# A change to a kernel

A Trainium2 kernel in raw Bass. Each change is traced through the code before it is run; then its result is given, and at the end why.

## The inputs

From the reference program:

~~~python
D_MODEL = 1024
BATCH = 1
SEQ = 1024
DEPTH = 1
HEAD_DIM = 64
ATTN_HEADS = 8
ATTN_KV_HEADS = 2
ATTN_GROUP = ATTN_HEADS // ATTN_KV_HEADS
RET_HEADS = 8
ATTN_WIDTH = ATTN_HEADS * HEAD_DIM
KV_WIDTH = ATTN_KV_HEADS * HEAD_DIM
RET_WIDTH = RET_HEADS * HEAD_DIM
MIX_WIDTH = ATTN_WIDTH + RET_WIDTH
IN_PROJ = ATTN_WIDTH + 2 * KV_WIDTH + 4 * RET_WIDTH
WINDOW = 128
BLOCK = 128
RET_CHUNK = 128
ROPE_THETA = 10000.0
D_FF = -(-8 * D_MODEL // (3 * 256)) * 256
EPS = 1e-6
NEG_INF = -1e30
DIL_GROUPS = ((128, 1), (512, 4), (2048, 16))
N_GROUPS = 3
HEADS_PER_GROUP = 4
N_ATTN_HEADS = N_GROUPS * HEADS_PER_GROUP
ATTN_W = N_ATTN_HEADS * HEAD_DIM
ATTN_OUT_W = HEADS_PER_GROUP * HEAD_DIM
BLK = 128
SGU_CHUNK = 128
SGU_GROUPS = 4
SGU_W = 512
SGU_GROUP_W = SGU_W // SGU_GROUPS
N_BRANCH = 2
IN_W = 3 * ATTN_W + 2 * SGU_W + N_BRANCH * D_MODEL
MEM_LEN = 256
MEM_HEADS = 4
MEM_HEAD_DIM = 128
MEM_W = MEM_HEADS * MEM_HEAD_DIM
D_FF_2 = -(-8 * D_MODEL // (3 * 256)) * 256
def setup_inputs(seed=0):
    out = dict(first_inputs(seed))
    for name, value in second_inputs(seed + 1).items():
        if name != "x":
            out[name + "_2"] = value
    return out
def setup_inputs(seed=0):
    import zlib
    import numpy as np
    out = dict(_drawn_inputs(seed))
    spreads = {}
    factors = {'q_norm_w': 8.0,
     'k_norm_w': 8.0,
     'attn_sink': 8.0,
     'ret_norm_w': 6.138,
     'ffn_norm_w': 3.774,
     'g_mix_2': 6.577,
     'b_gate_2': 4.126,
     'g_sgu_2': 8.0,
     'g_cross_2': 8.0,
     'g_mem_2': 8.0,
     'g_ffn_2': 13.162}
    for name, (base, spread) in spreads.items():
        noise = np.random.default_rng([zlib.crc32(name.encode()), seed]).standard_normal(out[name].shape)
        drawn = base * np.exp(spread * noise) if base else spread * noise
        out[name] = __import__('jax').numpy.asarray(drawn.astype(out[name].dtype))
    for name, factor in factors.items():
        out[name] = (out[name] * factor).astype(out[name].dtype)
    return out
~~~

## The kernel

This version passes the check below. Parts that the changes do not touch are left out, as marked.

~~~python
from contextlib import ExitStack
import numpy as np
import concourse.bass as bass
from concourse import mybir
F32 = mybir.dt.float32
F32R = mybir.dt.float32r
ACT = mybir.ActivationFunctionType
ALU = mybir.AluOpType
AX = mybir.AxisListType
P = 128
S = 1024
D = 1024
KT = D // P
HALF = 512
# ... lines 15 to 27 left out
U_US = U_VS + 4
# ... lines 29 to 35 left out
WO2_AT = [U_WO2 + t for t in (0, 1, 2, 3, 5, 7, 9, 11)]
# ... lines 37 to 59 left out
    done, slot, place, freed, after = {}, {}, {}, [], []
# ... lines 61 to 63 left out
        free = [freed[slot[k]] for k in slot if place[k] == at and k != key]
# ... lines 65 to 89 left out
DONE, SLOT, PLACE, AFTER, N_DONE = ffn_tables()
# ... lines 91 to 124 left out
OPERAND = {"P1": "B11", "P2": "B21", "P3": "B22", "P4": "T4", "P5": "T1", "P6": "T2", "P7": "T3"}
PART = {"B11": 0, "B21": 1, "B22": 2, "T1": 3, "T2": 4, "T3": 5, "T4": 6}
LAST_PART = {(0, 0): ("T2", "B11"), (0, 1): ("T4", "T3"), (1, 0): ("B21", "T1"), (1, 1): (None, "B22")}
# ... lines 128 to 134 left out
V_N1, V_F1, V_GMIX, V_GCROSS, V_GMEM, V_GFFN, V_GFIN = (8 * i for i in range(7))
V_BGATE = 56
V_QN, V_KN = 72, 73
# ... lines 138 to 143 left out
NKEEP = 136
# ... lines 145 to 185 left out
    def __init__(self, sem, n=0):
        self.sem, self.n, self.reg, self.per = sem, n, None, 0
# ... lines 188 to 198 left out
    uses, seen = [], [0] * 6
# ... lines 200 to 210 left out
def program(nc, xT, memT, ws, vec, cst, rope, bias, wsp, bsg, outT):
    ctx = ExitStack()
    uses = stage_bank_uses()
    def sem(name):
        return ctx.enter_context(nc.semaphore(name))
    with ctx:
# ... lines 217 to 228 left out
        CST = sb(ctx, "CST", [P, NKEEP])
        sb(ctx, "as_the_weights", [P, 32])
        ACC = sb(ctx, "ACC", [P, 2, HALF])
        SQ = sb(ctx, "SQ", [P, 2, HALF])
        XX = sb(ctx, "XX", [P, 2048])
        STAT = sb(ctx, "STAT", [P, 96])
        with ExitStack() as st:
            RK = sb(st, "RK", [P, 4, S])
            RV = sb(st, "RV", [P, NB, 512])
            RQ = sb(st, "RQ", [P, 4, S])
# ... lines 239 to 248 left out
        with ExitStack() as st:
# ... lines 250 to 252 left out
            BST = sb(st, "BST", [P, NB, 4, 64])
            TST = sb(st, "TST", [P, 4, 64])
            DB = sb(st, "DB", [P, 2, 2, P])
# ... lines 256 to 259 left out
            H = sb(st, "H", [P, KT, S])
# ... lines 261 to 273 left out
        with ExitStack() as st:
# ... lines 275 to 277 left out
            VS = sb(st, "VS", [P, NB, 512])
            QKV = [(sb(st, f"QG{b}", [P, 2, S]), sb(st, f"KG{b}", [P, 2, S]), sb(st, f"VG{b}", [P, NB, 2 * P]))
# ... lines 280 to 306 left out
        PS = ctx.enter_context(nc.psum_tensor("PS", [P, 8, HALF], F32))
        SB, OB, MB = 4, 6, 7
        IDENT, ONES = CST[:, 0:P], CST[:, P:NKEEP]
        def v(col, n=1):
            return VEC[:, col:col + n]
        def half(h):
            return slice(h * HALF, (h + 1) * HALF)
        def blk(b, n=1):
            return slice(b * P, (b + n) * P)
# ... lines 316 to 318 left out
        h_out, y_out = map(sem, ("h_out", "y_out"))
        x_part = [sem(f"x_part{q}") for q in range(4)]
        raw_in = [sem("raw_in0"), sem("raw_in1")]
        hi_split, unit_split = map(sem, ("hi_split", "unit_split"))
        full = [sem(f"bank{b}_full") for b in range(6)]
# ... lines 324 to 330 stand in the diff
        turned, pt_ready, pv_done, o_out = map(sem, ("turned", "pt_ready", "pv_done", "o_out"))
        act_step, dve_step = map(sem, ("act_step", "dve_step"))
        vec_ready, blocks_in = map(sem, ("vec_ready", "blocks_in"))
        r_tab_d, r_tab_a = map(sem, ("r_tab_d", "r_tab_a"))
        r_turned, r_kz, r_kv, r_state, r_qx, r_in, r_si, r_out, r_copied = map(sem, (
# ... lines 336 to 339 left out
        prod, w_sum, w_high, w_high0, w_low = map(sem, ("prod", "w_sum", "w_high", "w_high0", "w_low"))
# ... lines 341 to 355 left out
        vm_turned, vm_copied, final = map(sem, ("vm_turned", "vm_copied", "final"))
        block = ctx.enter_context(nc.Block())
        XS_N1, XS_Y1, XS_F1, XS_GMIX, XS_MG, XS_CR, XS_YC, XS_F2 = 0, 16, 32, 48, 64, 80, 96, 104
# ... lines 359 to 370 left out
        FST = QS[:, 0, half(1)].rearrange("p (a j d) -> p a j d", a=2, j=4)
# ... lines 372 to 401 left out
        def r_kv_bank(t):
            return OB + t % 2 if t < 7 else 2
# ... lines 404 to 410 stand in the diff
        KIND2 = "qqkkvv" * 3 + "ssss" + "uuuu" + "gg"
# ... lines 412 to 507 left out
        def plain_input(kt, h):
            return (BXH[:, kt], BXL[:, kt]) if h and kt < 4 else (XH[:, kt, half(h)], XL[:, kt, half(h)])
        def scaled_input(kt, h):
            return SC[:, kt % 4, 2 * (kt // 4) + h]
# ... lines 512 to 514 left out
        def _(sp):
# ... lines 516 to 540 left out
            def ffn(f, u0):
                for kind, b, q in LOADS:
                    if kind in ("down", "last"):
# ... lines 544 to 549 left out
                        else:
                            u += 4 * (q in ("A21", "A22", "again"))
                            c += P * (q in ("A12", "A22", "again"))
                            src, parts = ws[u:u + 4, :, c:c + P], 4
# ... lines 554 to 574 left out
            for u in range(U_WO2, U_CO):
                sp.wait_ge(unit_split, 2 * u - 2)
                sp.dma_start(WRAW[:, u % 2], ws[WS_MID[u] + N_FFN]).then_inc(raw_in[u % 2], 16)
            with sp.Fori(U_CO // 2, U_FFN2 // 2) as i:
                for j in range(2):
# ... lines 580 to 587 stand in the diff
        def _(pool):
# ... lines 589 to 626 left out
            def plain(f, b, u0):
                for q in QUARTERS:
# ... lines 629 to 634 left out
                    if b == 0:
                        pool.tensor_tensor(WHS[:, s % 4], weight(s), ONES[:, 0:1].to_broadcast((P, HALF)),
                                           ALU.mult).then_inc(w_high0, 1)
                        pool.wait_ge(w_high0, 4 * f + s + 1)
# ... lines 639 to 644 stand in the diff
                raw_loaded(pool, f, "fast", b, "A22")
# ... lines 646 to 693 left out
            def ffn(f, u0):
                for n, (kind, b, name) in enumerate(SEQ):
# ... lines 696 to 703 left out
                    else:
                        for q in range(4):
                            s = SLOT["last", b, q]
                            pool.wait_ge(w_high, (N_SLOT - 4) * f + s - 3)
# ... lines 708 to 714 stand in the diff
            for j in range(2):
                pool.wait_ge(raw_in[j], 16 * i + 16)
                for q in range(2):
                    c = slice(512 * q, 512 * q + 512)
                    pool.wait_ge(prod, DONE["last", LAST, 9 + 4 * j + 2 * q])
                    pool.tensor_tensor(WH[:, j, c], WRAW[:, j, c], ONES[:, 0:1].to_broadcast((P, 512)), ALU.mult).then_inc(hi_split, 1)
                    pool.wait_ge(hi_split, 4 * i + 2 * j + q + 1)
                    pool.tensor_tensor(WL[:, j, c], WRAW[:, j, c], WH[:, j, c].bitcast(F32), ALU.subtract).then_inc(unit_split, 1)
            with pool.Fori(i + 1, U_FFN2 // 2) as i:
# ... lines 724 to 729 stand in the diff
            def products(bank, j, kts, rh, rl, wcol=0, cols=HALF, hook=None, split=None):
                for n, kt in enumerate(kts):
# ... lines 732 to 741 left out
            def unit_half(u, h, hook=None):
                j = u % 2
                bank = 2 * j + h
                pe.wait_ge(free[bank], uses[u][bank])
                products(bank, j, range(KT), lambda kt: XH[:, kt, half(h)], lambda kt: XL[:, kt, half(h)], hook=hook,
                         split=None if h else 2 * u + 2)
            def first_units(u0, xs, between=None):
                for h in range(2):
# ... lines 750 to 754 left out
                    for m in range(KT + lag):
                        for u, kt in ((u0, m), (u0 + 1, m - lag)):
# ... lines 757 to 765 left out
                            pe.wait_ge(x_high, xs + 8 * h + kt + 1)
                            pe.matmul(PS[:, bank], WH[:, j, w], XH[:, kt, half(h)], start=(kt == 0), stop=False)
                            pe.matmul(PS[:, bank], WL[:, j, w], XH[:, kt, half(h)], start=False, stop=False)
                            pe.wait_ge(x_split, xs + 8 * h + kt + 1)
                            last = pe.matmul(PS[:, bank], WH[:, j, w], XL[:, kt, half(h)], start=False, stop=(kt == KT - 1))
# ... lines 771 to 806 stand in the diff
                k0, nk = window(b)
# ... lines 808 to 1014 left out
            def ffn(f, u0, xs, k):
                split = N_SLOT * f
                BEGIN = "P1", "P5", "P2"
                def three(bank, at, c, xh, xl, start, stop, on=False):
                    w = slice(c, c + P)
                    pe.matmul(PS[:, bank], WHS[:, at, w], xh, start=start and not on, stop=False, skip_group_check=on)
                    pe.matmul(PS[:, bank], WHS[:, at, w], xl, start=False, stop=False, skip_group_check=on)
# ... lines 1022 to 1039 stand in the diff
                            for m in range(2):
                                s = SLOT["plain", b, QUARTERS[m] if kt < 4 else QUARTERS[3 - m]]
                                bank = first + 2 * m + h
                                w = blk(kt % 4)
# ... lines 1044 to 1053 stand in the diff
                                    last.then_inc(prod, 1)
                def fast(b, name):
# ... lines 1056 to 1073 left out
                    for kt in range(4):
                        if b == 2 and name in ("P5", "P7", "P6", "P4"):
                            pe.wait_ge(t_split, 16 * f + 4 * kt + {"P5": 1, "P7": 2, "P6": 3, "P4": 4}[name])
                        xh, xl = fast_input(name, kt)
                        last = three(bank, PLACE[key], kt * P, xh, xl, kt == 0, kt == 3, name not in BEGIN)
                    last.then_inc(prod, 1)
                def down(i, name):
                    key = "down", i, name
                    low = part(OPERAND[name])
# ... lines 1083 to 1092 left out
                def last_outputs():
                    pe.wait_ge(hid_low, N_HID * (f + 1) - 1)
                    pe.wait_ge(hid_made, 44 * (f + 1))
                    for o in range(16):
# ... lines 1097 to 1101 left out
                            pe.wait_ge(hid_low, N_HID * (f + 1))
                        pe.wait_ge(w_low, split + SLOT[key] + 1)
# ... lines 1104 to 1117 stand in the diff
                    elif kind == "fast":
                        fast(b, name)
                    elif kind == "down":
# ... lines 1121 to 1169 left out
            def through_mb(k, n):
# ... lines 1171 to 1185 left out
                if item[0] == "v":
                    u = U_G[item[1]] + 4 + item[2]
                    src = [ACC[:, item[3], blk(c)] for c in range(4)]
# ... lines 1189 to 1191 left out
                else:
# ... lines 1193 to 1195 left out
                    src = [ACC[:, h, blk(c)] for c in range(4)]
                pe.wait_ge(m_free, nm.n)
                for c in range(4):
                    last = pe.transpose(PS[:, MB, blk(c)], src[c], IDENT)
# ... lines 1200 to 1207 stand in the diff
            for k, (u, h) in enumerate(SLOTS):
# ... lines 1209 to 1265 left out
            for n in range(1, 4):
# ... lines 1267 to 1276 left out
                if n == 2:
                    pe.wait_ge(mem_inv, 1)
                    for b in range(2):
                        last = pe.matmul(PS[:, MB, blk(b)], STAT[:, 42 + b:43 + b].to_broadcast((P, P)), IDENT,
                                         start=True, stop=True)
                    last.then_inc(mem_spread, 1)
            pe.wait_ge(mem_split, 1)
# ... lines 1284 to 1290 stand in the diff
                pe.wait_ge(free[bank], uses[u][bank] + 1)
                if n > 4:
                    pe.wait_ge(vm_copied, n - 4)
                for b in range(2):
# ... lines 1295 to 1303 stand in the diff
            memory_unit(4, cross_sums)
# ... lines 1305 to 1349 left out
            def cross_out(n, second, h, hook=None):
                u = U_CO + n
                j = u % 2
                bank = 4 + h if second else 2 * j + h
                pe.wait_ge(unit_split, 2 * u + 2)
                pe.wait_ge(free[bank], uses[u][bank])
                if n == 0:
                    pe.wait_ge(x_split, XS_YC + 4 * h + 4)
                products(bank, j, range(4), lambda kt: XH[:, kt, half(h)], lambda kt: XL[:, kt, half(h)],
                         wcol=4 * P * second, hook=hook)
# ... lines 1360 to 1369 left out
            for n in range(3):
                for second in (1, 0):
                    for h in range(2):
# ... lines 1373 to 1383 stand in the diff
            nsq = Count(squared)
            nm = Count(m_full)
            nx = Count(x_high)
            nsc = Count(scaled)
# ... lines 1388 to 1395 stand in the diff
            def high(dst, src, scale=1.0):
                act.activation(dst, src, ACT.Copy, scale=scale).then_inc(x_high, 1)
                nx.n += 1
            def norm_high(k, first=0, last=16):
                for n in range(first, last):
                    if n == 4 and k != 3:
                        norm_root(k, 1)
                    act.wait_ge(scaled, nsc.n + 1)
                    nsc.n += 1
# ... lines 1405 to 1414 stand in the diff
            def last_square4():
# ... lines 1416 to 1418 left out
            act.dma_start(ONES, cst[:, C_ONE:C_ONE + NKEEP - P]).then_inc(vec_in, 16)
# ... lines 1420 to 1439 left out
            x_square(1)
# ... lines 1441 to 1446 stand in the diff
            rst_copy(0)
            act.wait_ge(summed, 4)
            act.dma_start(XX[:, 1536:1920], cst[:, C_MASK:C_MASK + 3 * P]).then_inc(mask_in, 16)
            def evacuate1(g):
# ... lines 1451 to 1464 left out
                else:
                    scale = {"r": 0.125, "R": 1.0}.get(kind)
                    for r in range(4):
                        src = slice(32 * (r ^ 1), 32 * (r ^ 1) + 32)
# ... lines 1469 to 1591 left out
            def residual(u0, k):
                if k is None:
                    return
                with act.Fori(0, 3) as i:
                    nsq.loop(i, 4)
                    for j in range(2):
                        for h in range(2):
                            bank = 2 * j + h
                            act.wait_ge(free[bank], i + (uses[u0][bank] + 1))
                            act.wait_ge(summed, nsq.at(1))
# ... lines 1602 to 1607 stand in the diff
                    square(k, n, t, h, bank, uses[u0 + t][bank])
                norm_root(k, 0)
# ... lines 1610 to 1613 left out
            def ffn(f, k, last_square):
                hid, bases = 44 * f, N_DONE * f
                sums, keeps = N_SUMS * f, N_KEPT * f
                def high_part(s):
                    kind, b, name = SLOT_OF[s]
                    act.wait_ge(prod, bases + AFTER[s])
                    if kind in ("plain", "last"):
                        raw_loaded(act, f, kind, b, name)
                    elif name in ("P1", "P2", "P4"):
                        raw_loaded(act, f, kind, b, {"P1": "A11", "P2": "A12", "P4": "A22" if kind == "fast" else "again"}[name])
                    elif kind == "fast":
                        act.wait_ge(w_sum, 4 * (FAST * f + b - 2) + SUM_AT[OF_SUM[name]])
                    else:
                        act.wait_ge(d_sum, 4 * (LAST * f + b) + SUM_AT[OF_SUM[name]])
                    act.activation(WHS[:, PLACE[SLOT_OF[s]]], weight(s), ACT.Copy).then_inc(w_high, 1)
# ... lines 1629 to 1632 left out
                def tanh(b, h, src):
                    i = (b - 1) // 2
                    if b % 2:
                        act.wait_ge(kept, keeps + 4 * i + 1 + h)
                    elif b:
                        act.wait_ge(kept, keeps + 4 * i + 3 + h)
                        act.wait_ge(h_sums, sums + 4 * i + 4 - h)
                    act.activation(TH2[:, h], src, ACT.Tanh, scale=0.5).then_inc(th_made, 1)
# ... lines 1641 to 1651 left out
                def t_highs(kt):
                    base = 16 * f + 4 * kt
                    act.wait_ge(t_made, base + 1)
                    act.activation(XH[:, kt, half(1)], XX[:, 0:HALF], ACT.Copy).then_inc(t_high, 1)
                    act.wait_ge(t_made, base + 4)
                    for n, at in ((1, 2), (2, 0), (3, 4)):
                        act.activation(TR[:, kt, at], XX[:, HALF * n:HALF * (n + 1)], ACT.Copy).then_inc(t_high, 1)
                for n in range(16):
                    kt, h = n % 8, n // 8
                    if n == 1:
                        last_square()
                    if n == 4:
                        norm_root(k, 1)
# ... lines 1665 to 1687 stand in the diff
                    act.wait_ge(prod, bases + DONE["plain", 1, ("g0", "g1")[h]])
                    tanh(1, h, PS[:, 4 + h])
# ... lines 1690 to 1724 left out
                def down(i, name):
# ... lines 1726 to 1744 left out
                    high_parts(DONE["down", i, name, 3])
                for kind, b, name in SEQ[2:]:
                    if kind == "fast":
                        fast(b, name)
# ... lines 1749 to 1769 stand in the diff
            act.wait_ge(x_split, XS_GMIX + 16)
# ... lines 1771 to 1774 left out
            def evacuate2(k):
# ... lines 1776 to 1780 left out
                if kind in "qkv":
# ... lines 1782 to 1784 left out
                    if kind == "v":
                        act.wait_ge(m_full, mb_before(k + 1))
                        dst = ACC[:].rearrange("p a b -> p (a b)")
                    else:
                        dst = QKV[g % 2][0 if kind == "q" else 1][:, m % 2]
                    src = d.rearrange("p (j r) -> p j r", r=(1, 4, 16)[g])
                    act.activation(by_residue(dst, h, g), src, ACT.Copy,
                                   scale=0.125 if kind == "q" else 1.0).then_inc(free[bank], 1)
# ... lines 1793 to 1965 left out
            for c in range(18):
# ... lines 1967 to 1974 left out
                if c >= 2:
# ... lines 1976 to 1979 left out
                    act.activation(pt3(a), PS[:, 4 + a % 2].rearrange("p (a b) -> p a b", a=2),
                                   ACT.Copy).then_inc(pt_ready, 1)
# ... lines 1982 to 1987 stand in the diff
                bank = 4 + h if t % 2 else 2 * (u % 2) + h
                square(4, n, t, h, bank, uses[u][bank])
                if n == 13:
# ... lines 1991 to 1996 stand in the diff
            nsm = Count(summed)
            nx = Count(x_high)
            nsc = Count(scaled)
            def link(ins):
                ins.then_inc(dve_step, 1)
                nst.n += 1
# ... lines 2003 to 2020 stand in the diff
            def norm_step(k, gain, n):
                if n < 16:
                    kt, h = n % 8, n // 8
                    if n == 5:
                        norm_inverse(k, 1)
                    if kt == 0:
                        dve.wait_ge(spread, 2 * k + h + 1)
                    if nx.n:
                        dve.wait_ge(x_split, nx.n)
                    dve.scalar_tensor_tensor(out=XX[:, (n % 2) * HALF:(n % 2 + 1) * HALF], in0=H[:, kt, half(h)],
                                             scalar=v(gain + kt), in1=PS[:, OB + h], op0=ALU.mult,
                                             op1=ALU.mult).then_inc(scaled, 1)
                    nsc.n += 1
                if n:
                    m = n - 1
                    if n == 16:
                        dve.wait_ge(scaled, nsc.n)
                    low(XL[:, m % 8, half(m // 8)], XX[:, (m % 2) * HALF:(m % 2 + 1) * HALF],
                        XH[:, m % 8, half(m // 8)])
# ... lines 2040 to 2274 left out
            def residual(u0, k=None):
                sums = k is not None
                with dve.Fori(0, 3 if sums else 4) as i:
                    if sums:
                        nsm.loop(i, 4)
                    for j in range(2):
                        for h in range(2):
# ... lines 2282 to 2285 left out
                            if sums:
                                dve.wait_ge(squared, nsm.at() + 1)
                                dve.tensor_tensor(ACC[:, h], ACC[:, h], SQ[:, h], ALU.add).then_inc(summed, 1)
                                nsm.n += 1
                if sums:
                    nsm.end(3)
                    for n in range(12, 15):
# ... lines 2293 to 2300 stand in the diff
            def last_result4():
                add_squares(4, 14, 1)
                add_result(6, 1, 3, uses[U_CO + 3][3])
            def final_step(n):
                kt, h = n % 8, n // 8
                if kt == 0:
                    dve.wait_ge(spread, 10 + h + 1)
                x = H[:, kt, half(h)]
                dve.scalar_tensor_tensor(out=x, in0=x, scalar=v(V_GFIN + kt), in1=PS[:, OB + h], op0=ALU.mult,
                                         op1=ALU.mult).then_inc(final, 1)
            def ffn(f, k, gain, last_result):
                hid, bases = 44 * f, N_DONE * f
                highs, sums, keeps = N_HID * f, N_SUMS * f, N_KEPT * f
# ... lines 2314 to 2321 stand in the diff
                            dve.wait_ge(spread, 2 * k + h + 1)
# ... lines 2323 to 2340 stand in the diff
                    dve.tensor_tensor(t2, b22, t1, ALU.subtract).then_inc(t_made, 1)
                    dve.wait_ge(t_made, base + 3)
                    dve.tensor_tensor(t4, b21, t2, ALU.subtract).then_inc(t_made, 1)
                    dve.wait_ge(t_high, base + 1)
                    dve.tensor_tensor(XL[:, kt, half(1)], t1, XH[:, kt, half(1)].bitcast(F32), ALU.subtract).then_inc(t_split, 1)
                    for n, (t, at) in enumerate(((t3, 2), (t2, 0), (t4, 4))):
                        dve.wait_ge(t_high, base + n + 2)
                        dve.tensor_tensor(TR[:, kt, at + 1], t, TR[:, kt, at].bitcast(F32), ALU.subtract).then_inc(t_split, 1)
# ... lines 2349 to 2360 left out
                def last_low(n, h, src):
                    hi, lo = last_part(n, h)
# ... lines 2363 to 2367 left out
                def other_sums(i):
# ... lines 2369 to 2371 left out
                    dve.tensor_tensor(value("T2"), TH2[:, 1], value("T1"), ALU.subtract).then_inc(h_sums, 1)
                    dve.wait_ge(h_sums, sums + 4 * i + 3)
                    dve.tensor_tensor(value("T4"), TH2[:, 0], value("T2"), ALU.subtract).then_inc(h_sums, 1)
                def plain_half(b, h):
# ... lines 2376 to 2386 stand in the diff
                    at, chain = FAST * f + b - 2, PS[:, chain_bank(b)]
                    if name == "P2":
                        dve.wait_ge(prod, bases + DONE["fast", b, name])
# ... lines 2390 to 2436 left out
                def last_outputs():
                    dve.wait_ge(w_low, N_SLOT * f + SLOT["fast", FT - 1, "P5"] + 1)
                    dve.wait_ge(hid_made, hid + 44)
# ... lines 2440 to 2461 stand in the diff
                        fast(b, name)
                    elif kind == "down":
# ... lines 2464 to 2466 left out
            dve.wait_ge(x_in, 16)
# ... lines 2468 to 2474 stand in the diff
                nk = 2 * P if has_prev(s) else P
# ... lines 2476 to 2609 left out
            for t in range(8):
# ... lines 2611 to 2616 left out
                for h in range(2):
                    u = WO2_AT[t]
                    bank = 2 * (u % 2) + h
                    if (t, h) == (7, 1):
# ... lines 2621 to 2627 stand in the diff
                if t == 1:
                    dve.wait_ge(mem_root, 1)
                    dve.reciprocal(STAT[:, 42:44], STAT[:, 40:42]).then_inc(mem_inv, 1)
                if t == 2:
                    dve.wait_ge(mem_spread, 1)
                    for kt in range(KT):
# ... lines 2634 to 2640 stand in the diff
                    dve.wait_ge(scores, 80 + c + 1)
# ... lines 2642 to 2661 left out
            for n in range(15):
                t, h = cross_tile(n)
# ... lines 2664 to 2676 stand in the diff
def pad(u):
# ... lines 2678 to 2752 left out
~~~

## The check

Each version is built for the chip and then run in the instruction-level simulator with its race detector on. The run must end, and the outputs must be finite and agree with the reference within bounds. A version can fail by a data race, a semaphore race, a deadlock, NaN or inf, wrong values, a read of memory that it has not written, or a refusal by the build. The simulator fills memory that was never written with NaN and refuses most reads of bytes that still belong to an earlier tile. The race detector takes semaphore waits and drains, with what follows from them, as order. Queue order serves between TensorE's matmuls and transposes, except in the row-tile case below; on another engine it does not order a compute instruction's write after an earlier compute instruction's read, whatever the distance. It also counts as data races, when nothing orders them, two engines on one PSUM bank and 32-partition quadrant, reads included; two matmuls from different row tiles of one tiling mode into one bank and quadrant; and two Pool instructions in which different Q7 cores both read or both write the same 16 partitions, the cores being counted from each operand's start partition. A wait on an engine's compute instruction covers its earlier compute instructions. Most reads of SBUF or PSUM bytes last written under another tensor's name are refused, padding included.

## Change 1, to the kernel above

~~~diff
--- before.py
+++ after.py
@@ -324,7 +324,8 @@
         free = [sem(f"bank{b}_free") for b in range(6)]
         scaled, x_high, x_split = map(sem, ("scaled", "x_high", "x_split"))
         squared, summed = map(sem, ("squared", "summed"))
-        col_sum, root, inv_root, spread, sq_read = map(sem, ("col_sum", "root", "inv_root", "spread", "sq_read"))
+        col_sum, root, inv_root, spread = map(sem, ("col_sum", "root", "inv_root", "spread"))
+        x_low2, final_gain, spread_copied, final2 = map(sem, ("x_low2", "final_gain", "spread_copied", "final2"))
         m_full, m_free = map(sem, ("m_full", "m_free"))
         sq_ready, proj_done, rot_read = map(sem, ("sq_ready", "proj_done", "rot_read"))
         scores, masked, negmax, exped, probs = map(sem, ("scores", "masked", "negmax", "exped", "probs"))
@@ -404,7 +405,9 @@
         def r_bank(n):
             return (3, 1, 3, 1)[n] if n < 4 else n
         SQ_BASE = {k: 16 * k - 12 for k in range(1, 6)}
-        SUM_BASE = {1: 4, 2: 18, 3: 30, 4: 44, 5: 58}
+        SUMS = {1: (15, 16), 2: (8, 16), 3: (15, 16), 4: (14, 16), 5: (8, 14)}
+        LOW2 = (5, 7, 9, 10, 11, 13, 14)
+        FINAL2 = 4, 5
         def unit_done(eng, u):
             eng.wait_ge(full[2 * (u % 2) + 1], u // 2 + 1)
         SLOTS = slots(U_G[0], U_GATE + 2)
@@ -580,8 +583,11 @@
                     sp.wait_ge(unit_split, 4 * i + 2 * j - 2)
                     sp.dma_start(WRAW[:, j], ws[2 * i + (j + N_FFN)]).then_inc(raw_in[j], 16)
             ffn(1, U_FFN2)
-            for n, (h, first, last) in enumerate(((0, 0, 4), (0, 4, 8), (1, 0, 4), (1, 4, 6), (1, 6, 8))):
-                sp.wait_ge(final, 8 * h + last)
+            for h, first, last in ((0, 0, 4), (0, 4, 8), (1, 0, 4), (1, 6, 8), (1, 4, 6)):
+                if (h, first) == (1, 4):
+                    sp.wait_ge(final2, 2)
+                else:
+                    sp.wait_ge(final, 14 if (h, last) == (1, 8) else 8 * h + last)
                 sp.dma_start(outT[:, first:last, half(h)], H[:, first:last, half(h)]).then_inc(y_out, 16)
             sp.wait_ge(y_out, 80)
         @block.gpsimd
@@ -639,6 +645,11 @@
                     else:
                         pool.wait_ge(w_high, (N_SLOT - 4) * f + s - 3)
                     low_part(f, s)
+                if b == 0:
+                    for n in LOW2:
+                        pool.wait_ge(x_high, (XS_F1, XS_F2)[f] + n + 1)
+                        xh, xl = plain_input(n % 8, n // 8)
+                        pool.tensor_tensor(xl, scaled_input(n % 8, n // 8), xh.bitcast(F32), ALU.subtract).then_inc(x_low2, 1)
             def first_sum(f, b):
                 pool.wait_ge(w_low, N_SLOT * f + (SLOT["fast", b - 1, "P5"] + 1 if b > 2 else 8))
                 raw_loaded(pool, f, "fast", b, "A21")
@@ -708,7 +719,7 @@
                             low_part(f, s)
                 for n in range(8):
                     pool.wait_ge(squared, SQ_BASE[2 + 3 * f] + n + 1)
-                    pool.wait_ge(summed, SUM_BASE[2 + 3 * f] + n)
+                    pool.wait_ge(summed, SQ_BASE[2 + 3 * f] + n)
                     pool.tensor_tensor(ACC[:, 0], ACC[:, 0], SQ[:, n % 2], ALU.add).then_inc(summed, 1)
             ffn(0, U_FFN1)
             i = U_FFN1 // 2
@@ -724,6 +735,10 @@
                 for j in range(2):
                     split_unit(i, j, True)
             ffn(1, U_FFN2)
+            pool.wait_ge(spread_copied, 1)
+            for n, t in enumerate(FINAL2):
+                pool.wait_ge(final_gain, n + 1)
+                pool.tensor_tensor(H[:, t, half(1)], H[:, t, half(1)], XX[:, 0:HALF], ALU.mult).then_inc(final2, 1)
         @block.tensor
         def _(pe):
             nm = Count(m_full)
@@ -771,36 +786,36 @@
                             if kt == KT - 1:
                                 last.then_inc(full[bank], 1)
             def norm_sums(k, h):
-                pe.wait_ge(summed, 2 * h + 2 if not k else SUM_BASE[k] + (8 + 4 * h if k in (2, 5) else 13 + h))
+                more = (k, h) == (5, 1)
+                pe.wait_ge(summed, SQ_BASE[k] + SUMS[k][h] if k else 2 * h + 2)
                 for b in range(4 * h, 4 * h + 4):
-                    last = pe.matmul(PS[:, MB, b:b + 1], ACC[:, b // 4, blk(b % 4)], ONES[:, 0:1], start=not k or b == 4 * h,
-                                     stop=not k or (k in (2, 5) and h == 0 and b == 3))
-                if not k or (k in (2, 5) and h == 0):
+                    last = pe.matmul(PS[:, MB, b:b + 1], ACC[:, b // 4, blk(b % 4)], ONES[:, 0:1], start=b == 4 * h or not more,
+                                     stop=not more)
+                if not more:
                     last.then_inc(col_sum, 1)
-            def norm_square(k, h, n):
-                pe.wait_ge(squared, SQ_BASE[k] + n + 1)
-                end = h == 0 or n == 15
+            def last_square(n):
+                pe.wait_ge(squared, SQ_BASE[5] + n + 1)
                 for b in range(4):
-                    last = pe.matmul(PS[:, MB, 4 * h + b:4 * h + b + 1], SQ[:, n % 2, blk(b)], ONES[:, 0:1], start=False,
-                                     stop=end and b == 3)
-                last.then_inc(col_sum if end else sq_read, 1)
+                    last = pe.matmul(PS[:, MB, 4 + b:5 + b], SQ[:, n % 2, blk(b)], ONES[:, 0:1], start=False,
+                                     stop=n == 15 and b == 3)
+                if n == 15:
+                    last.then_inc(col_sum, 1)
             def norm_spread(k, h):
                 pe.wait_ge(inv_root, 2 * k + h + 1)
                 for b in range(4 * h, 4 * h + 4):
                     last = pe.matmul(PS[:, OB + h, blk(b % 4)], STAT[:, 8 + b:9 + b].to_broadcast((P, P)), IDENT,
                                      start=True, stop=True)
                 last.then_inc(spread, 1)
-            def first_half_norm(k, n, sums_at, spread_at):
+            def first_half_norm(k, sums_at, spread_at):
                 def hook(kt):
                     if kt == sums_at:
                         norm_sums(k, 0)
-                        norm_square(k, 0, n)
                     if kt == spread_at:
                         norm_spread(k, 0)
                 return hook
             def last_unit(u, k):
                 for h in range(2):
-                    unit_half(u, h, first_half_norm(k, 14, 3, 6) if h else None)
+                    unit_half(u, h, first_half_norm(k, 4, 7) if h else None)
             pe.wait_ge(vec_in, 48)
             def scores1(s):
                 b, j = step1(s)
@@ -1022,18 +1037,14 @@
                     return pe.matmul(PS[:, bank], WLS[:, at, w], xh, start=False, stop=stop, skip_group_check=on)
                 def plain(b):
                     first = 4 * b
-                    if b == 0:
-                        for bank in range(4):
-                            pe.wait_ge(free[bank], uses[u0][bank])
-                    else:
+                    if b:
                         pe.wait_ge(x_split, xs + 16)
                         pe.wait_ge(free[4], uses[u0][4])
                         pe.wait_ge(free[5], uses[u0][5])
                     for h in range(2):
                         for kt in range(KT):
-                            if b == 0 and h == 0 and kt == 2:
+                            if b == 0 and h == 0 and kt == 3:
                                 norm_sums(k, 1)
-                                norm_square(k, 1, 15)
                             if b == 0 and h == 0 and kt == 6:
                                 norm_spread(k, 1)
                             xh, xl = plain_input(kt, h)
@@ -1044,10 +1055,14 @@
                                 if h == 0 and kt % 4 == 0:
                                     pe.wait_ge(w_low, split + s + 1)
                                 if b == 0:
+                                    if kt == 0:
+                                        pe.wait_ge(free[bank], uses[u0][bank])
                                     pe.wait_ge(x_high, xs + 8 * h + kt + 1)
                                 pe.matmul(PS[:, bank], WHS[:, s % 4, w], xh, start=(kt == 0), stop=False)
                                 pe.matmul(PS[:, bank], WLS[:, s % 4, w], xh, start=False, stop=False)
-                                if b == 0:
+                                if b == 0 and 8 * h + kt in LOW2:
+                                    pe.wait_ge(x_low2, len(LOW2) * f + LOW2.index(8 * h + kt) + 1)
+                                elif b == 0:
                                     pe.wait_ge(x_split, xs + 8 * h + kt + 1)
                                 last = pe.matmul(PS[:, bank], WHS[:, s % 4, w], xl, start=False, stop=(kt == KT - 1))
                                 if kt == KT - 1 or (h, kt, m) == (1, 3, 1):
@@ -1104,14 +1119,10 @@
                         for n in range(2):
                             last = three(o % 4, PLACE[key], 2 * P * (t % 2) + n * P, *last_part(n, h), n == 0, n == 1)
                         last.then_inc(prod, 1)
-                        if o == 11:
+                        if o == 12:
                             norm_sums(k + 1, 0)
-                        if o == 13:
+                        if o == 14:
                             norm_spread(k + 1, 0)
-                        if o == 14:
-                            norm_sums(k + 1, 1)
-                        if o >= 14:
-                            norm_square(k + 1, 1, o - 2)
                 for kind, b, name in SEQ:
                     if kind == "plain":
                         plain(b)
@@ -1200,8 +1211,8 @@
                 last.then_inc(m_full, 1)
                 nm.n += 1
             def mix_norm(h, kt):
-                if h == 0 and kt in (1, 3):
-                    norm_square(2, 1, 14 + kt // 2)
+                if (h, kt) == (0, 3):
+                    norm_sums(2, 1)
                 if (h, kt) == (0, 6):
                     norm_spread(2, 1)
             first_units(U_G[0], XS_GMIX, mix_norm)
@@ -1284,7 +1295,7 @@
             for n in range(4, 8):
                 memory_unit(n - 4)
                 for h in range(2):
-                    unit_half(WO2_AT[n], h, first_half_norm(3, 14, 3, 6) if (n, h) == (7, 1) else None)
+                    unit_half(WO2_AT[n], h, first_half_norm(3, 4, 7) if (n, h) == (7, 1) else None)
             def turn_memory(n):
                 u = MEM_AT[n]
                 bank = 2 * (u % 2) + 1
@@ -1295,9 +1306,8 @@
                     last = pe.transpose(PS[:, 4, blk(b)], ACC[:, n % 2, blk(b)], IDENT)
                 last.then_inc(vm_turned, 1)
             def cross_sums(kt):
-                if kt == 4:
+                if kt == 6:
                     norm_sums(3, 1)
-                    norm_square(3, 1, 15)
             def cross_norm(h, kt):
                 if (h, kt) == (0, 6):
                     norm_spread(3, 1)
@@ -1373,11 +1383,12 @@
                         if (n, second, h) != (0, 0, 0):
                             cross_out(n, second, h)
             for h in range(2):
-                cross_out(3, 1, h, first_half_norm(4, 13, 3, None) if h else None)
-                cross_out(3, 0, h, first_half_norm(4, 13, None, 2) if h else None)
+                cross_out(3, 1, h, first_half_norm(4, 4, None) if h else None)
+                cross_out(3, 0, h, first_half_norm(4, None, 0) if h else None)
             ffn(1, U_FFN2, XS_F2, 4)
-            norm_square(5, 1, 14)
-            norm_square(5, 1, 15)
+            norm_sums(5, 1)
+            last_square(14)
+            last_square(15)
             norm_spread(5, 1)
         @block.scalar
         def _(act):
@@ -1388,8 +1399,6 @@
             def load_sqrt():
                 act.activation(STAT[:, 57:58], v(V_EPS), ACT.Sqrt)
             def norm_root(k, h):
-                if h == 0:
-                    load_sqrt()
                 act.wait_ge(col_sum, 2 * k + h + 1)
                 act.activation(STAT[:, 4 * h:4 * h + 4], PS[:, MB, 4 * h:4 * h + 4], ACT.Sqrt, scale=1.0 / D,
                                bias=v(V_EPS)).then_inc(root, 1)
@@ -1405,10 +1414,8 @@
                     high(XH[:, n % 8, half(n // 8)], XX[:, (n % 2) * HALF:(n % 2 + 1) * HALF])
             def square(k, n, t, h, bank, use):
                 act.wait_ge(free[bank], use + 1)
-                if k == 4 and n == 15:
-                    act.wait_ge(col_sum, 2 * k + 1)
-                elif n >= 2:
-                    act.wait_ge(summed, SUM_BASE[k] + n - 1)
+                if n >= 2:
+                    act.wait_ge(summed, SQ_BASE[k] + n - 1)
                 act.activation(SQ[:, n % 2], H[:, t, half(h)], ACT.Square).then_inc(squared, 1)
             def last_square1():
                 square(1, 15, 7, 1, 3, uses[U_WO1 + 7][3])
@@ -1441,6 +1448,7 @@
             x_highs(2)
             x_highs(3)
             x_square(2)
+            load_sqrt()
             norm_root(0, 0)
             x_square(3)
             nsq.n = 4
@@ -1602,6 +1610,7 @@
                             act.activation(SQ[:, h], H[:, 2 * i + j, half(h)], ACT.Square).then_inc(squared, 1)
                             nsq.n += 1
                 nsq.end(3)
+                load_sqrt()
                 for n in range(12, 15):
                     t, h = n // 2, n % 2
                     bank = 2 * (t % 2) + h
@@ -1665,23 +1674,23 @@
                     act.wait_ge(scaled, nsc.n + 1)
                     nsc.n += 1
                     high(plain_input(kt, h)[0], scaled_input(kt, h))
-                act.wait_ge(prod, bases + DONE["plain", 0, "g0"])
-                tanh(0, 0, PS[:, 0])
                 t_highs(0)
                 high_part(4)
                 high_part(5)
+                t_highs(1)
+                act.wait_ge(prod, bases + DONE["plain", 0, "g0"])
+                tanh(0, 0, PS[:, 0])
+                high_part(6)
+                high_part(7)
                 act.wait_ge(prod, bases + DONE["plain", 0, "g1"])
                 tanh(0, 1, PS[:, 1])
-                high_part(6)
-                high_part(7)
-                t_highs(1)
                 t_highs(2)
+                t_highs(3)
                 high_part(8)
                 high_part(9)
                 act.wait_ge(hid_made, hid + 2)
                 keep("B11", 0)
                 keep("T3", 1)
-                t_highs(3)
                 high_part(10)
                 high_part(11)
                 for h in range(2):
@@ -1749,21 +1758,20 @@
                     elif kind == "down":
                         down(b, name)
                     else:
+                        load_sqrt()
                         for o in range(16):
                             act.wait_ge(h_added, N_ADDED * (f + 1) - 16 + o + 1)
-                            if o >= 14:
-                                act.wait_ge(sq_read, 3 * f + o - 13)
-                            elif o >= 2:
-                                act.wait_ge(summed, SUM_BASE[k + 1] + o - 1)
+                            if o >= 2:
+                                act.wait_ge(summed, SQ_BASE[k + 1] + o - 1)
                             t, h = down_tile(o)
                             act.activation(SQ[:, o % 2], H[:, t, half(h)], ACT.Square).then_inc(squared, 1)
-                            if o == 11:
+                            if o == 12:
                                 norm_root(k + 1, 0)
-                            if f == 0 and o >= 14:
-                                norm_high(2, o - 14, o - 13)
+                            if f == 0 and o == 14:
+                                norm_high(2, 0, 1)
             residual(U_WO1, 1)
             ffn(0, 1, last_square1)
-            norm_high(2, 2, 3)
+            norm_high(2, 1, 3)
             act.dma_start(H_DRAM, H[:]).then_inc(h_out, 16)
             norm_high(2, 3)
             act.wait_ge(h_out, 16)
@@ -1982,6 +1990,7 @@
                 if c == 16:
                     split_cross(0)
             split_cross(1)
+            load_sqrt()
             for n in range(15):
                 t, h = cross_tile(n)
                 u = U_CO + t // 2
@@ -1991,6 +2000,11 @@
                     norm_root(4, 0)
             ffn(1, 4, last_square4)
             norm_root(5, 1)
+            act.wait_ge(squared, SQ_BASE[5] + 16)
+            for t in FINAL2:
+                act.activation(H[:, t, half(1)], H[:, t, half(1)], ACT.Copy, scale=v(V_GFIN + t)).then_inc(final_gain, 1)
+            act.wait_ge(spread, 12)
+            act.activation(XX[:, 0:HALF], PS[:, OB + 1], ACT.Copy).then_inc(spread_copied, 1)
         @block.vector
         def _(dve):
             nst = Count(dve_step)
@@ -2003,18 +2017,19 @@
                 dve.wait_ge(dve_step, nst.at())
             def add_squares(k, n, h):
                 dve.wait_ge(squared, SQ_BASE[k] + n + 1)
+                dve.wait_ge(summed, SQ_BASE[k] + n)
                 dve.tensor_tensor(ACC[:, h], ACC[:, h], SQ[:, n % 2], ALU.add).then_inc(summed, 1)
             def clear_sums():
                 link(dve.memset(ACC[:], 0.0))
-            def low(dst, src, hi, scale=None):
-                dve.wait_ge(x_high, nx.n + 1)
-                nx.n += 1
+            def low(dst, src, hi, scale=None, tiles=1):
+                dve.wait_ge(x_high, nx.n + tiles)
+                nx.n += tiles
                 if scale is None:
                     ins = dve.tensor_tensor(dst, src, hi.bitcast(F32), ALU.subtract)
                 else:
                     ins = dve.scalar_tensor_tensor(out=dst, in0=src, scalar=scale, in1=hi.bitcast(F32),
                                                    op0=ALU.mult, op1=ALU.subtract)
-                ins.then_inc(x_split, 1)
+                ins.then_inc(x_split, tiles)
             def norm_inverse(k, h):
                 dve.wait_ge(root, 2 * k + h + 1)
                 dve.reciprocal(STAT[:, 8 + 4 * h:12 + 4 * h], STAT[:, 4 * h:4 * h + 4]).then_inc(inv_root, 1)
@@ -2293,8 +2308,7 @@
                         t, h = n // 2, n % 2
                         bank = 2 * (t % 2) + h
                         add_result(t, h, bank, uses[u0 + t][bank])
-                        if n < 14:
-                            add_squares(k, n, h)
+                        add_squares(k, n, h)
                     norm_inverse(k, 0)
             def last_result1():
                 add_result(7, 1, 3, uses[U_WO1 + 7][3])
@@ -2314,8 +2328,6 @@
                 for n in range(17):
                     if n < 16:
                         kt, h = n % 8, n // 8
-                        if n == 2:
-                            last_result()
                         if n == 5:
                             norm_inverse(k, 1)
                         if kt == 0:
@@ -2323,18 +2335,23 @@
                         dve.scalar_tensor_tensor(out=scaled_input(kt, h), in0=H[:, kt, half(h)], scalar=v(gain + kt),
                                                  in1=PS[:, OB + h], op0=ALU.mult, op1=ALU.mult).then_inc(scaled, 1)
                         nsc.n += 1
-                    if n:
+                        if n == 0:
+                            last_result()
+                        if n == 2:
+                            add_squares(k, 15, 1)
+                    if n and n - 1 not in LOW2:
                         kt, h = (n - 1) % 8, (n - 1) // 8
                         if n == 16:
                             dve.wait_ge(scaled, nsc.n)
                         xh, xl = plain_input(kt, h)
-                        low(xl, scaled_input(kt, h), xh)
+                        low(xl, scaled_input(kt, h), xh, tiles=n - 1 - max((m for m in range(n - 1) if m not in LOW2), default=-1))
                 def t_sums(kt):
                     base = 16 * f + 4 * kt
                     t1, t3, t2, t4 = (XX[:, HALF * n:HALF * (n + 1)] for n in range(4))
                     b11, b12, b21, b22 = (SC[:, kt, n] for n in range(4))
                     if kt:
                         dve.wait_ge(t_split, base)
+                        dve.wait_ge(x_low2, len(LOW2) * f + max(n for n in range(len(LOW2)) if LOW2[n] % 4 == kt) + 1)
                     dve.tensor_tensor(t1, b12, b11, ALU.subtract).then_inc(t_made, 1)
                     dve.tensor_tensor(t3, b22, b12, ALU.subtract).then_inc(t_made, 1)
                     dve.wait_ge(t_made, base + 1)
@@ -2376,11 +2393,12 @@
                     gate(b, h, PS[:, 4 * b + h])
                     dve.wait_ge(prod, bases + DONE["plain", b, ("u0", "u1")[h]])
                     hidden(b, h, PS[:, 4 * b + 2 + h])
+                t_sums(0)
+                t_sums(1)
                 plain_half(0, 0)
-                t_sums(0)
                 plain_half(0, 1)
-                for kt in range(1, 4):
-                    t_sums(kt)
+                t_sums(2)
+                t_sums(3)
                 for h in range(2):
                     plain_half(1, h)
                 def fast(b, name):
@@ -2440,22 +2458,23 @@
                     clear_sums()
                     dve.wait_ge(w_low, N_SLOT * (f + 1))
                     for o in range(16):
-                        if o >= 14:
+                        if o == 15:
                             if f:
-                                final_step(o - 14)
+                                final_step(0)
                             else:
-                                norm_step(2, V_GMIX, o - 14)
+                                norm_step(2, V_GMIX, 0)
+                                norm_step(2, V_GMIX, 1)
                         t, h = down_tile(o)
                         dve.wait_ge(prod, bases + DONE["last", LAST, o])
                         dve.tensor_tensor(H[:, t, half(h)], H[:, t, half(h)], PS[:, o % 4], ALU.add).then_inc(h_added, 1)
-                        if 9 <= o < 13:
+                        if 9 <= o < 16 - f:
                             if o == 9:
-                                dve.wait_ge(summed, SUM_BASE[k + 1] + 8)
+                                dve.wait_ge(summed, SQ_BASE[k + 1] + 8)
                             else:
-                                dve.wait_ge(summed, SUM_BASE[k + 1] + o - 1)
+                                dve.wait_ge(summed, SQ_BASE[k + 1] + o - 1)
                             dve.wait_ge(squared, SQ_BASE[k + 1] + o)
                             dve.tensor_tensor(ACC[:, 1], ACC[:, 1], SQ[:, (o - 1) % 2], ALU.add).then_inc(summed, 1)
-                        if o == 12:
+                        if o == 13:
                             norm_inverse(k + 1, 0)
                 for kind, b, name in SEQ[2:]:
                     if kind == "fast":
@@ -2468,7 +2487,9 @@
             dve.wait_ge(x_in2, 16)
             residual(U_WO1, 1)
             ffn(0, 1, V_F1, last_result1)
-            for n in range(2, 17):
+            norm_step(2, V_GMIX, 2)
+            add_squares(2, 15, 1)
+            for n in range(3, 17):
                 norm_step(2, V_GMIX, n)
             def soft2(s):
                 g, b, j = place(s)
@@ -2621,7 +2642,7 @@
                         for n in range(2):
                             norm_step(3, V_GCROSS, n)
                     add_result(t, h, bank, uses[u][bank])
-                    if t < 7:
+                    if (t, h) != (7, 1):
                         add_squares(3, 2 * t + h, h)
                     if (t, h) == (7, 0):
                         norm_inverse(3, 0)
@@ -2634,7 +2655,9 @@
                         last = dve.scalar_tensor_tensor(out=XX[:, kt * MEM:(kt + 1) * MEM], in0=MT[:, kt], scalar=v(V_GMEM + kt),
                                                         in1=PS[:, MB, 0:MEM], op0=ALU.mult, op1=ALU.mult)
                     last.then_inc(mem_val, 1)
-            for n in range(2, 17):
+            norm_step(3, V_GCROSS, 2)
+            add_squares(3, 15, 1)
+            for n in range(3, 17):
                 norm_step(3, V_GCROSS, n)
             for c in range(20):
                 if c < 16:
@@ -2664,13 +2687,16 @@
                 u = U_CO + t // 2
                 bank = 4 + h if t % 2 else 2 * (u % 2) + h
                 add_result(t, h, bank, uses[u][bank])
-                if n < 13:
+                if n < 14:
                     add_squares(4, n, h)
-            norm_inverse(4, 0)
+                if n == 13:
+                    norm_inverse(4, 0)
             ffn(1, 4, V_GFFN, last_result4)
-            norm_inverse(5, 1)
-            for n in range(2, 16):
-                final_step(n)
+            for n in range(1, 16):
+                if n == 5:
+                    norm_inverse(5, 1)
+                if n < 8 or n - 8 not in FINAL2:
+                    final_step(n)
 def tiles(w, perm=None):
     k, n = w.shape
     return w.reshape(k // P, P, n // P, P).transpose(2, 1, 0, 3).reshape(n // P, P, k // P * P)
~~~

### Trace

1. The hunks in order.
   - Semaphores: `sq_read` goes; `x_low2, final_gain, spread_copied, final2` come in.
   - `SUM_BASE` becomes `SUMS`; `LOW2` and `FINAL2 = 4, 5` are new.
   - SP: the last two output DMAs are reordered, on `final` and `final2`.
   - Pool: seven low tiles for `LOW2`, the sum base changes, and there is a tail multiply of H[:, 4:6, half(1)] by XX[:, 0:512].
   - PE: `norm_sums` loses `norm_square`; `last_square` is only for k=5; `free` waits move into the loop; `x_low2` waits are added; hooks move.
   - ACT: `load_sqrt` is placed by hand; square waits change; tanh and `t_highs` are reordered; the tail makes gain copies of H and copies PS[:, OB + 1] to XX.
   - DVE: `add_squares` waits on `summed`; `low` takes `tiles`; `t_sums` move; final steps 12 and 13 are skipped; tiles 14 and 15 are summed.

2. Bases: `SQ_BASE[k] = 16k - 12` gives 4, 20, 36, 52, 68. Does `summed` keep that pace? For k=1 to 4 all 16 squares are now added, 16 increments each, so the bases are 4, 20, 36, 52, 68. For k=5, Pool adds 8 (to 76) and DVE adds for o=9..14 (`9 <= o < 16 - f`, f=1), reaching 82. `SUMS[5] = (8, 14)` asks for 76 and 82. The counts agree.

3. Order inside a norm, k=2: Pool takes n=0..7 (21 to 28), and DVE at o=9..15 takes n=8..14, reaching 35. After `norm_step(2, V_GMIX, 2)` comes `add_squares(2, 15, 1)`, which waits for summed 20+15=35 and squared 36. PE's `norm_sums(2, 1)` at (0, 3) waits for 36. Can it hang? DVE step 2 needs x_split and x_high of the first tiles; ACT gives x_high with `norm_high(2, 0, 1)` and `norm_high(2, 1, 3)`, and DVE's own `low` gives x_split. Of DVE's steps the first to need PE's sum is `norm_inverse` at step 5, through ACT's `norm_root`, and PE at kt=3 needs only tiles 0 to 3. No cycle.

4. SQ reuse: ACT's square o waits for summed base+o-1, the sum of n=o-2 in the same half of SQ. For k=5, o=15 waits for 82, which is n=13. Tiles 14 and 15 stay in SQ[0] and SQ[1] for `last_square`, and nothing printed writes SQ afterwards.

5. Tail of ffn(1): DVE runs `final_step(0)` before adding o=15 and waits for spread 11. PE issues that spread after o=14's products, on inv_root 11. DVE makes inv_root at o=13 from root, which ACT makes after square 12 from col_sum, and PE makes that after o=12 on summed 76. Square 12 needs 79, which DVE supplies at o=11. Every link lies earlier on its own queue.

6. k=5 sums: `norm_sums(5, 1)` starts only at b=4. The Trainium skill's PSUM page says the first flag clears the bank's bits and not its data, so columns 5 to 7 overwrite on clear bits and `last_square` then accumulates. Columns 0 to 3 were already read by `norm_root(5, 0)`: inv_root 11, spread and DVE come after it. The other norms use start and stop for each column. These values are right.

7. k=4: DVE adds n=0..13, reaching 66, and `norm_sums(4, 0)` asks for 52+14=66. `last_result4` then adds 14 (67), adds the result of (6, 1), and `add_squares(4, 15, 1)` reaches 68. ACT's square 15 waits for 66. Consistent.

8. LOW2 counts: DVE lows run for m=0,1,2,3,4,6,8,12,15. `tiles` is 1 for 0 to 4, then 2 for 6, 2 for 8, 4 for 12 and 3 for 15; the sum is 16, so `xs + 16` still holds. Pool waits for x_high of its tile before it reads `scaled_input` and xh, and x_high follows scaled. PE's x_low2 indices are 7f+1 to 7f+7. Does PE's `x_split >= xs+16` in `plain(1)` miss Pool's tiles? PE already waited for x_low2 for each of them in `plain(0)`. Closed.

9. Reordered T sums: `t_sums(1)` waits for t_split 4, given by t_sums(0) after ACT's `t_highs(0)`, which stands before the tanh. ACT's `t_highs(1)` precedes `tanh(0, 0)`, while DVE's `plain_half` follows `t_sums(1)`. `high_part(4)` and `high_part(5)` wait for PE products, and those need no T part. ACT's `t_highs(2)` and `t_highs(3)` stand after tanh(0, 1), and DVE's `t_sums(2)` and `t_sums(3)` after `plain_half(0, 1)`. The printed chain has no cycle; `AFTER` is partly unseen.

10. Final outputs: `final` counts steps 0..7 (8), 8..11 (12) and 14, 15 (14). SP waits for 4, 8, 12, 14 and final2 2, which match. H[:, 4:6, half(1)] is scaled by ACT after squared 84, then multiplied by Pool after `final_gain`. DVE skips these tiles. The operands are legal: ACT reads PSUM, Pool reads SBUF only.

11. XX[:, 0:HALF] is overwritten by ACT after `act.wait_ge(spread, 12)`. PE's spread 12 follows inv_root 12, which comes from DVE after its earlier XX work. Pool waits for `spread_copied`. These bytes are ordered.

12. The source of that copy is PS[:, OB + 1], bank 7. Who else is there after spread 12? DVE's `final_step(8)` has h=1 and kt=0, waits `spread, 10 + h + 1` = 12, and reads `in1=PS[:, OB + h]`, also bank 7, all 128 partitions. Steps 9, 10, 11, 14 and 15 read the same bank.
    - Does DVE wait for ACT? `spread_copied` is waited on only by Pool, and no printed DVE wait after `norm_inverse(5, 1)` concerns an ACT increment.
    - Does ACT wait for DVE? Its last waits are squared 84 and spread 12; DVE increments `final` for SP alone.
    - Both start from the same PE increment. The PSUM page says two engines reading one bank and quadrant collide, reads included, and the check counts that as a race.
    The two accesses are unordered on every schedule.

13. The race at bank 7 is certain from printed lines: ACT's `act.activation(XX[:, 0:HALF], PS[:, OB + 1], ACT.Copy)` against DVE's `final_step(8)` and the steps after it. The sum counts, the low-tile counts and the waits traced show no deadlock ahead of it, and the values would be finite and right. Residual doubt lies in left-out lines and in whether the detector needs overlap in time; both engines wait for the same increment. The forecast is a data race by PSUM bank conflict in the final norm.

Verdict before the run: it fails with a data race (chance of passing: 5 in 100).

### Result

The version deadlocked.

~~~text
DeadlockException: Deadlock detected!
simulate(): machine quiescent with 44 timeline(s) still parked — deadlock:
  core 0 I-13860: parked on SemWait { wait: SyncWait { sync_type: semaphore, id: 140, ant_name: Some("inv_root"), wait_mode: sem_ge_imm, wait_value: Some(9), wait_reg: None }, receive_overhead_ns: 29 }
  core 0 I-1877: parked on SemWait { wait: SyncWait { sync_type: semaphore, id: 124, ant_name: Some("bank3_full"), wait_mode: sem_ge_imm, wait_value: Some(52), wait_reg: None }, receive_overhead_ns: 8 }
  core 0 I-20748: parked on SemWait { wait: SyncWait { sync_type: semaphore, id: 138, ant_name: Some("col_sum"), wait_mode: se
~~~

## Trying a fix

The message has one timeline parked on `inv_root` 9 and another on `col_sum`, whose value is cut. `norm_spread(4, 0)` waits for 2*4+0+1 = 9. Its chain is `norm_sums(4, 0)`, `norm_root`, `norm_inverse`. The change hooks that sum at kt 4 through `first_half_norm(4, 4, None)`, but `cross_out` runs `products` over `range(4)`, so kt ends at 3 and the sum is never issued. ACT then likely waits for `col_sum` 9; `bank3_full` 52 likely awaits the blocked last unit. A repair must issue the sum before the spread: kt 3 of `cross_out(3, 1, 1)` does. The other moved hooks ran or lie inside KT. Step 12's separate fault, hidden behind this, is mended too: DVE must wait for `spread_copied` before `final_step(8)` reads bank 7.

~~~diff
--- before.py
+++ after.py
@@ -1384,5 +1384,5 @@
                             cross_out(n, second, h)
             for h in range(2):
-                cross_out(3, 1, h, first_half_norm(4, 4, None) if h else None)
+                cross_out(3, 1, h, first_half_norm(4, 3, None) if h else None)
                 cross_out(3, 0, h, first_half_norm(4, None, 0) if h else None)
             ffn(1, U_FFN2, XS_F2, 4)
@@ -2696,4 +2696,6 @@
                 if n == 5:
                     norm_inverse(5, 1)
+                if n == 8:
+                    dve.wait_ge(spread_copied, 1)
                 if n < 8 or n - 8 not in FINAL2:
                     final_step(n)
~~~

At kt 3 the sum needs `summed` 66, supplied by tiles 0 to 13, whose products precede `cross_out(3, 1, 1)`. The spread at kt 0 of the next call then gets `inv_root` 9. The new DVE wait closes no cycle: ACT's copy needs `spread` 12, which follows `norm_inverse(5, 1)` at n = 5, and its own squares. The counts stay as they are. The remaining risk is a fault in the second `ffn` or the tail, which the deadlock kept from running. Chance of passing: 83 in 100.

The patched version passed the check.

The run confirms that both hunks together pass; the patched version was not run on a chip. The patch cures the hang. It puts the sum back at position 3, where it stood before the change, and keeps the new position 0 of the spread. Neither hunk was run alone, so the `spread_copied` wait is not proven by a run of its own. It makes DVE's `final_step(8)` wait for ACT's copy and gives up their overlap. The pass bears out that the other moved hooks are reached, since a missing sum or spread would leave a later wait short; the loop inside `memory_unit` is left out. The line in `products` that calls the hook is left out too; that it passes `kt` is read from `def hook(kt)`.

## Why change 1 failed

The deciding rule comes from the code: a hook position must lie in the range of the loop that calls the hook, or its action and its increment are never issued. Before the change, position 3 was inside `range(4)`, and that protected these lines. A chip would hang too, since no instruction supplies the missing increment.

For the race of step 12 the rule is the check's: two engines on one PSUM bank and quadrant need an order between them, reads included.

The trace in hindsight. Step 7 went wrong. It counted `norm_sums(4, 0)` as waiting for 66 and wrote "Consistent", assuming that the call is made. Step 1 noted only that "hooks move", and no step tried each new position against its loop, though for `cross_out` both were printed. Step 13's claim that no deadlock lies ahead of the race falls with it, and so does its forecast that the run would end in a data race.

The race of step 12 lies in the k=5 tail, after the hang, so the run of the failing version did not reach it. Its reasoning stands on printed lines. The patched version orders DVE behind the copy, so its pass neither shows nor refutes that race.

To carry over. When a change moves an action to another index of a per-iteration hook, check each new index against the range of the loop that calls it; an index the loop never reaches drops the action and its increment silently.
